# A change to a kernel

A Trainium2 kernel in Tile for eight cores. Each change is traced through the code before it is run; then its result is given, and at the end why.

## The inputs

From the reference program:

~~~python
D_MODEL = 2048
BATCH = 1
SEQ = 512
DEPTH = 1
CHUNK = 64
SSM_WIDTH = D_MODEL // 2
SSM_GROUP = 16
SSM_GROUPS = SSM_WIDTH // SSM_GROUP
SSM_STATE = 64
SSM_DT_MIN = 0.001
SSM_DT_MAX = 0.1
GDN_HEADS = 8
GDN_DK = 128
GDN_DV = 128
GDN_KDIM = GDN_HEADS * GDN_DK
GDN_VDIM = GDN_HEADS * GDN_DV
GDN_CONV_CH = 2 * GDN_KDIM + GDN_VDIM
CONV_WIDTH = 4
GDN_DT_MIN = 0.001
GDN_DT_MAX = 0.1
GDN_A_MAX = 16.0
FFN_HIDDEN = -(-8 * D_MODEL // (3 * 256)) * 256
IN_SIZES = (SSM_WIDTH, GDN_KDIM, GDN_KDIM, GDN_VDIM, GDN_VDIM, GDN_HEADS, GDN_HEADS, D_MODEL, D_MODEL)
PROJ_IN = sum(IN_SIZES)
DEEPNORM_ALPHA = (2 * DEPTH) ** 0.25
DEEPNORM_BETA = (8 * DEPTH) ** -0.25
LN_EPS = 1e-5
NORM_EPS = 1e-6
kernel_name = 'hybrid_s5_gdn_deepnorm_adaln'
_first_inputs = setup_float32
_narrow_inputs = setup_float32
~~~

The reference program's inputs, by name, type and shape, before any split over the cores:

~~~text
x: bfloat16 [1, 512, 2048]
c: bfloat16 [1, 2048]
w_ada: bfloat16 [1, 2048, 12288]
b_ada: bfloat16 [1, 12288]
w_in: bfloat16 [1, 2048, 9232]
ssm_lam_re: bfloat16 [1, 64, 64]
ssm_lam_im: bfloat16 [1, 64, 64]
ssm_log_dt: bfloat16 [1, 64]
ssm_b_re: bfloat16 [1, 64, 64, 16]
ssm_b_im: bfloat16 [1, 64, 64, 16]
ssm_c_re: bfloat16 [1, 64, 16, 64]
ssm_c_im: bfloat16 [1, 64, 16, 64]
ssm_d: bfloat16 [1, 1024]
ssm_w_glu: bfloat16 [1, 1024, 1024]
ssm_b_glu: bfloat16 [1, 1024]
gdn_conv_w: bfloat16 [1, 4, 3072]
gdn_a_log: bfloat16 [1, 8]
gdn_dt_bias: bfloat16 [1, 8]
gdn_norm_w: bfloat16 [1, 128]
w_up_ssm: bfloat16 [1, 1024, 2048]
w_up_gdn: bfloat16 [1, 1024, 2048]
w_mix_out: bfloat16 [1, 2048, 2048]
ln1_g: bfloat16 [1, 2048]
ln1_b: bfloat16 [1, 2048]
ffn_w_in: bfloat16 [1, 2048, 11264]
ffn_w_out: bfloat16 [1, 5632, 2048]
ln2_g: bfloat16 [1, 2048]
ln2_b: bfloat16 [1, 2048]
~~~

## The kernel

This version passes the check below. Parts that the changes do not touch are left out, as marked.

~~~python
import numpy as np
import ml_dtypes
import concourse.bass as bass
from concourse import mybir
from concourse.kernels.custom_comms.mesh import tile_mesh_einops_device
BF = mybir.dt.bfloat16
I32 = mybir.dt.int32
F32 = mybir.dt.float32
AF = mybir.ActivationFunctionType
OP = mybir.AluOpType
RG = [list(range(8))]
ALPHA = 2.0 ** 0.25
LN_EPS = 1e-5
def input_shard_spec():
    s8 = ("core_a", "core_b", "hbm")
    return {
        "ssm_lam_re": (None, s8, None), "ssm_lam_im": (None, s8, None), "ssm_log_dt": (None, s8),
        "ssm_b_re": (None, s8, None, None), "ssm_b_im": (None, s8, None, None),
        "ssm_c_re": (None, s8, None, None), "ssm_c_im": (None, s8, None, None),
        "ssm_d": (None, s8), "ssm_w_glu": (None, None, s8), "ssm_b_glu": (None, s8),
        "gdn_a_log": (None, s8), "gdn_dt_bias": (None, s8),
        "w_up_ssm": (None, None, s8), "w_up_gdn": (None, None, s8), "w_mix_out": (None, s8, None),
        "ffn_w_out": (None, s8, None),
    }
def _constants():
    i = np.arange(128)
    ident = np.eye(128)
    negm = np.where(i[None, :] >= i[:, None], 0.0, -1e30)
    levels = []
# ... lines 30 to 40 left out
    for o in range(8):
        sel8[o, o::8] = 1.0
    cb = np.concatenate([ident, swap, negm, bd, wide, sel8] + levels, axis=1)
    U = (i[:, None] <= i[None, :]).astype(np.float32)
    gm = ((i[:, None] // 16) == np.arange(8)[None, :]).astype(np.float32)
    sg1 = np.where(i < 64, 1.0, -1.0)[:, None]
    pair = ((i[:, None] // 8) == (i[None, :] // 8)).astype(np.float32) / 8
    mult = np.tile(np.concatenate([np.arange(64), np.arange(9)])[None, :], (128, 1))
    cf = np.concatenate([gm, sg1, -sg1, mult, U, pair], axis=1).astype(np.float32)
    return cb.astype(ml_dtypes.bfloat16), cf
def kernel(tc, ins, outs):
    nc = tc.nc
    pid = nc.partition_id()
    A, G = nc.scalar, nc.gpsimd
    out = outs[0]
# ... lines 56 to 60 left out
    def act(o, i, f, bias=0.0, scale=1.0):
        return A.activation(o, i, f, bias=bias, scale=scale)
    def tt(o, a, b, op, eng=None):
        return (eng or V).tensor_tensor(out=o, in0=a, in1=b, op=op)
    def ts(o, a, s1, op0, s2=None, op1=None, eng=None):
        kw = {} if op1 is None else {"op1": op1}
        return (eng or V).tensor_scalar(out=o, in0=a, scalar1=s1, scalar2=s2, op0=op0, **kw)
    def stt(o, a, s, b, op0, op1):
        return V.scalar_tensor_tensor(out=o, in0=a, scalar=s, in1=b, op0=op0, op1=op1)
    def after(inst, first):
        tc.add_manual_dep(inst.ins, first.ins.name,
                          mybir.DependencyInfo(mybir.DependencyClass.Sync, mybir.DependencyReason.DATA), reason="order of loads")
    def follow(inst, first):
        tc.add_manual_dep(inst.ins, first.ins.name,
                          mybir.DependencyInfo(mybir.DependencyClass.NoSync, mybir.DependencyReason.DATA), reason="order of issue")
    class Ordered:
        on, last = False, None
        def chain(self, i):
            if self.on and self.last is not None:
                follow(i, self.last)
            self.last = i
            return i
        def matmul(self, *a, **k):
            return self.chain(nc.tensor.matmul(*a, **k))
        def transpose(self, *a, **k):
            return self.chain(nc.tensor.transpose(*a, **k))
    T = Ordered()
    class OrderedVector:
        on, last = False, None
        def __getattr__(self, name):
            f = getattr(nc.vector, name)
            def call(*a, **k):
                i = f(*a, **k)
                if self.on:
                    if self.last is not None:
                        follow(i, self.last)
                    self.last = i
                return i
            return call
    V = OrderedVector()
    with tc.sbuf_pool(name="cst", bufs=1) as cp, tc.sbuf_pool(name="one", bufs=1) as sp, \
# ... lines 102 to 105 left out
        def big():
            return pb.tile([128, 512], F32, name="big")
        def fill():
            return pf.tile([128, 512], F32, name="fill")
        misc = pmi.tile([128, 512], F32, name="misc")
        def sm(dt=F32):
            return pm.tile([128, 512 if dt == F32 else 1024], dt, name="sm" if dt == F32 else "smb", tag="sm")
        def S16(i, name):
            return p16.tile([128, 8192], BF, name=name, tag=f"s{i}")
        def S8(i, name):
            return p16.tile([128, 4096], BF, name=name, tag=f"s{i}")
        def S4(i, name):
            return p4.tile([128, 2048], BF, name=name, tag=f"q{i}")
        A.preload_act_table_set("natural_log_exp_and_others")
        xs = S4(0, "xs")[0:64, :]
        nc.sync.dma_start(out=xs, in_=x_in[bass.ds(pid * 64, 64), :])
        ada_src = ins["w_ada"][0].rearrange("(p k) (j x) -> p k j x", p=128, j=6)
        ada = [None] * 3
        def load_ada(q, slot):
            ada[q] = S16(slot, "ada")[:].rearrange("p (k x) -> p k x", k=16)
            return [nc.sync.dma_start(out=ada[q][:, :, j * 256:(j + 1) * 256],
                                      in_=ada_src[:, :, 2 * q + j, bass.ds(pid * 256, 256)]) for j in range(2)]
        c_t = sp.tile([128, 16], BF, name="c_t")
        idt = cp.tile([128, 256], BF, name="idt")
# ... lines 130 to 132 left out
        cb = cp.tile([128, cb_np.shape[1] - 256], BF, name="cb")
        ident = idt[:, 0:128]
        swapm = idt[:, 128:256]
        negm = cb[:, 0:128]
# ... lines 137 to 140 left out
        cf = cp.tile([128, cf_np.shape[1]], F32, name="cf")
        gmask = cf[:, 0:8]
        sg1 = cf[:, 8:9]
        sg2 = cf[:, 9:10]
        mult = cf[:, 10:83]
        U = cf[:, 83:211]
        pairm = cf[:, 211:339]
        rows = sp.tile([11, 384], BF, name="rows")
        V.memset(rows[:], 0.0)
        nc.sync.dma_start(out=rows[0:6, 0:256], in_=ins["b_ada"][0].rearrange("(j x) -> j x", j=6)[:, bass.ds(pid * 256, 256)])
        nc.sync.dma_start(out=rows[6:7, 0:128], in_=ins["gdn_norm_w"][0:1, :])
        nc.sync.dma_start(out=rows[6:7, 128:256], in_=ins["ssm_b_glu"][0:1, :])
        nc.sync.dma_start(out=rows[6:7, 256:384], in_=ins["ssm_d"][0:1, :])
        nc.sync.dma_start(out=rows[7:11, :].rearrange("k (s c) -> k s c", s=3),
                          in_=ins["gdn_conv_w"][0].rearrange("k (s x) -> k s x", s=3)[:, :, bass.ds(pid * 128, 128)])
        nc.sync.dma_start(out=cf[:, 0:83], in_=cf_d[:, 0:83])
        W = ins["w_in"][0].rearrange("(k p) c -> p k c", p=128)
        wqu = S16(4, "wqkvu")
        wqkv = wqu[:, 0:6144].rearrange("p (s k c) -> p s k c", s=3, k=16)
        wu = wqu[:, 6144:8192].rearrange("p (k c) -> p k c", k=16)
        nc.sync.dma_start(out=wqkv[:, 1, 0:4], in_=W[:, 0:4, bass.ds(pid * 128 + 2048, 128)])
        alog = sp.tile([128, 2], BF, name="alog")
        ldt = sp.tile([128, 8], BF, name="ldt")
        lam8 = sp.tile([8, 2, 128], BF, name="lam8")
        b1 = sp.tile([128, 8, 16], BF, name="b1")
        cc1 = sp.tile([128, 128], BF, name="cc1")
        G.dma_start(out=ldt[:], in_=ins["ssm_log_dt"][0:1, :].to_broadcast([128, 8]))
        for s, nm in enumerate(("ssm_lam_re", "ssm_lam_im")):
            G.dma_start(out=lam8[:, s, 0:64], in_=ins[nm][0])
        G.dma_start(out=b1[0:64], in_=ins["ssm_b_re"][0].rearrange("g p h -> p g h"))
        G.dma_start(out=b1[64:128], in_=ins["ssm_b_im"][0].rearrange("g p h -> p g h"))
        G.dma_start(out=cc1[:, 0:64], in_=ins["ssm_c_re"][0].rearrange("g o p -> (g o) p"))
        G.dma_start(out=cc1[:, 64:128], in_=ins["ssm_c_im"][0].rearrange("g o p -> (g o) p"))
        G.dma_start(out=alog[:, 0:1], in_=ins["gdn_a_log"][0:1, :].to_broadcast([128, 1]))
        G.dma_start(out=alog[:, 1:2], in_=ins["gdn_dt_bias"][0:1, :].to_broadcast([128, 1]))
        epst = cp.tile([128, 5], F32, name="epst")
# ... lines 177 to 181 left out
        onesb = cp.tile([128, 1], BF, name="onesb")
        V.memset(onesb[:], 1.0)
        c128 = cp.tile([128, 128], BF, name="c128")
        V.memset(c128[:], 1.0 / 128)
        c13 = cp.tile([128, 128], BF, name="c13")
        V.memset(c13[:], 2.0 ** -13)
        onesf = cp.tile([128, 128], F32, name="onesf")
        V.memset(onesf[:], 1.0)
        st = sp.tile([64, 4, 6], F32, name="st")
        for k in range(4):
            V.bn_stats(out=st[:, k, :], in_=xs[:, k * 512:(k + 1) * 512])
        mv = sp.tile([64, 2], F32, name="mv")
        V.bn_aggr(out=mv[:], in_=st[:].rearrange("p a b -> p (a b)"))
        rs1 = sp.tile([64, 1], F32, name="rs1")
# ... lines 196 to 198 left out
        ts(xh, xs, mv[:, 0:1], OP.subtract, rs1[:], OP.mult)
        psx = sm(BF)
        for k in range(16):
            T.transpose(psx[:, k * 64:(k + 1) * 64], xh[:, k * 128:(k + 1) * 128], ident[0:64, 0:64])
        xT = sp.tile([128, 1024], BF, name="xT")
        V.tensor_copy(xT[:, 0:1024], psx[:])
        xmodt = sp.tile([128, 4], F32, name="xmod")
        xmod = xmodt[:]
        xga = p16.tile([128, 8192], BF, name="xg", tag="s3")[:].rearrange("p (r f) -> p r f", r=8)
        tile_mesh_einops_device(tc, xga.bitcast(F32), xT[:].bitcast(F32), repeat="R p f -> S p R f", replica_groups=RG)
        cs_f = sp.tile([128, 16], F32, name="cs_f")
# ... lines 210 to 213 left out
        cs = sp.tile([128, 16], BF, name="cs")
        tt(cs[:], cs_f[:], c_t[:], OP.mult)
        psr = sm(BF)
        for b in range(3):
            psr_last = T.transpose(psr[:, b * 12:b * 12 + 11], rows[:, b * 128:(b + 1) * 128], ident[0:11, 0:11])
        cols = sp.tile([128, 3, 11], F32, name="cols")
        V.tensor_copy(cols[:], psr[:, 0:36].rearrange("p (b j) -> p b j", b=3)[:, :, 0:11])
        mods = sp.tile([128, 6, 2], F32, name="mods")
        mod_mm = []
        def mod_part(q):
            pmod = misc[:, 32 + 4 * q:36 + 4 * q]
            for j in range(2):
                for b in range(2):
                    o = j * 2 + b
                    for k in range(16):
                        mod_mm.append(T.matmul(pmod[:, o:o + 1], lhsT=ada[q][:, k, j * 256 + b * 128:j * 256 + (b + 1) * 128],
                                 rhs=cs[:, k:k + 1], start=(k == 0), stop=(k == 15)))
            return tt(mods[:, 2 * q:2 * q + 2, :], pmod[:, 0:4].rearrange("p (j b) -> p j b", j=2),
               cols[:, 0:2, 2 * q:2 * q + 2].rearrange("p b j -> p j b"), OP.add)
# ... lines 233 to 235 left out
        modgt = sp.tile([128, 8, 4], F32, name="modg")
        modg = modgt[:]
        tile_mesh_einops_device(tc, modg, xmod, repeat="R p f -> S p R f", replica_groups=RG, stream="part")
        sc1 = sp.tile([128, 8, 2], F32, name="sc1")
        ts(sc1[:], modg[:, :, 2:4], 1.0, OP.add)
        h = S16(6, "h")[:].rearrange("p (k t) -> p k t", k=16)
        for k in range(16):
            r, b = k // 2, k % 2
            o = h[:, k, :].rearrange("p (r t) -> p r t", r=8)
            if k % 3 == 2:
                h_act = act(o, xg[:, :, k, :], AF.Identity, bias=modg[:, r, b:b + 1], scale=sc1[:, r, b:b + 1])
            else:
                h_last = ts(o, xg[:, :, k, :], sc1[:, r, b:b + 1], OP.mult, modg[:, r, b:b + 1], OP.add)
        prev = [first, first]
        def load(o, i, window=0):
            d = nc.sync.dma_start(out=o, in_=i)
            after(d, prev[-window] if window else first)
            if window:
                prev.append(d)
        wba16 = sp.tile([128, 16, 16], BF, name="wba16")
        load(wqkv[:, 1, 4:8], W[:, 4:8, bass.ds(pid * 128 + 2048, 128)])
        load(wqkv[:, 1, 8:16], W[:, 8:16, bass.ds(pid * 128 + 2048, 128)])
        load(wba16[:], W[:, :, 5120:5136])
        load(wu, W[:, :, bass.ds(pid * 128, 128)])
        load(cb[:], cb_d[:, 256:])
        load(cf[:, 83:], cf_d[:, 83:])
        load(wqkv[:, 0], W[:, :, bass.ds(pid * 128 + 1024, 128)])
        wv = S4(2, "wv")[:].rearrange("p (k c) -> p k c", k=16)
        load(wv, W[:, :, bass.ds(pid * 128 + 3072, 128)])
        with tc.sbuf_pool(name="k2", bufs=1) as p2, tc.sbuf_pool(name="k1", bufs=1) as p1:
            cnt = [0]
            def K2(name, dt=BF, tag=None):
                return p2.tile([128, 1024 if dt == BF else 512], dt, name=name, tag=tag or name)
            def K1(name, tag=None, bufs=1):
                return p1.tile([128, 512], BF, name=name, tag=tag or name, bufs=bufs)
            V.tensor_copy(lam8[:, :, 64:128], lam8[:, :, 0:64])
            pb2 = sm()
            T.matmul(pb2[:, 0:128], lhsT=swapm, rhs=b1[:].rearrange("p g h -> p (g h)"), start=True, stop=True)
            b2 = sp.tile([128, 8, 16], BF, name="b2")
            V.tensor_copy(b2[:].rearrange("p g h -> p (g h)"), pb2[:, 0:128])
            plam = sm(BF)
            for s in range(2):
                plam_last = T.transpose(plam[:, s * 8:(s + 1) * 8], lam8[:, s, :], ident[0:8, 0:8])
            pC = sm()
            T.matmul(pC[:, 0:128], lhsT=cc1[:], rhs=ident, start=True, stop=True)
            pc_last = T.matmul(pC[:, 128:256], lhsT=cc1[:], rhs=swapm, start=True, stop=True)
            pwarm = fill()
            for k in range(14):
                w_ = T.matmul(pwarm[:], lhsT=ident, rhs=xT[:, 0:512], start=True, stop=True)
                if k == 0:
                    follow(w_, psr_last)
# ... lines 287 to 289 left out
            lam = sp.tile([128, 2, 8], F32, name="lam")
            V.tensor_copy(lam[:].rearrange("p a b -> p (a b)"), plam[:, 0:16])
            lr, li = lam[:, 0, :], lam[:, 1, :]
            def t8(nm, n=8):
                return sp.tile([128, n], F32, name=nm)
# ... lines 295 to 300 left out
            MAGIC = 12582912.0
# ... lines 302 to 305 left out
            ts(th[:], th[:], 3.1415925, OP.min, -3.1415925, OP.max)
            tmp1 = K2("tmp1", F32)
            tmp2 = K2("tmp2", F32)
            def cmul(oR, oI, aR, aI, bR, bI, eng=None):
                n = 1
# ... lines 311 to 328 left out
            def reduce(t, k, behind=None):
                ts(k, t, float(1 / (2 * np.pi)), OP.mult, MAGIC, OP.add)
                ts(k, k, -MAGIC, OP.add)
                r_ = stt(t, k, -6.28125, t, OP.mult, OP.add)
                if behind is not None:
                    follow(r_, behind)
                stt(t, k, -0.0019353071795864769, t, OP.mult, OP.add)
                ts(t, t, 3.1415925, OP.min, -3.1415925, OP.max)
# ... lines 337 to 341 left out
            for t, lo, n in ((th8, 0, 64), (th, 64, 9)):
                tt(ang[:, lo * 8:(lo + n) * 8].rearrange("p (g c) -> p g c", g=8), t[:].unsqueeze(2).to_broadcast([128, 8, n]),
                   mult[:, lo:lo + n].unsqueeze(1).to_broadcast([128, 8, n]), OP.mult)
            reduce(ang, akk, h_last)
            ml = sp.tile([128, 8, 9], F32, name="ml")
            tt(ml[:], lrd[:].unsqueeze(2).to_broadcast([128, 8, 9]), mult[:, 64:73].unsqueeze(1).to_broadcast([128, 8, 9]), OP.mult)
            act(ml[:], ml[:], AF.Exp)
            last_exp = act(mag8[:], lrd[:], AF.Exp, scale=8.0)
            sil = A.preload_act_table_set("silu_and_others")
            follow(sil, last_exp)
            follow(sil, h_act)
            follow(act(sn, ang, AF.Sin), sil)
            act(akk, ang, AF.Abs)
            follow(act(cs_, akk, AF.Sin, bias=epst[:, 3:4], scale=-1.0), sil)
            with tc.issue_after(h_last.ins):
                ts(sn, sn, sg2, OP.mult)
                ER, EI = sp.tile([128, 8, 64], F32, name="ER"), sp.tile([128, 8, 64], F32, name="EI")
                fl = lambda t: t[:].rearrange("p g c -> p (g c)")
                A.copy(fl(ER), cs_[:, 0:512])
                A.copy(fl(EI), sn[:, 0:512])
                PR = sp.tile([128, 8, 9], F32, name="PR")
                PI = sp.tile([128, 8, 9], F32, name="PI")
                tt(fl(PR), cs_[:, 512:584], fl(ml), OP.mult)
                tt(fl(PI), sn[:, 512:584], fl(ml), OP.mult)
                nr, nli, den, tden = t8("nr"), t8("nli"), t8("den"), t8("tden")
                ts(nr[:], PR[:, :, 1], -1.0, OP.add)
                ts(nli[:], li, sg1, OP.mult)
                tt(den[:], lr, lr, OP.mult)
                tt(tden[:], li, li, OP.mult)
                tt(den[:], den[:], tden[:], OP.add)
                V.reciprocal(den[:], den[:])
                fR, fI = t8("fR"), t8("fI")
                cmul(fR[:], fI[:], nr[:], PI[:, :, 1], lr, nli[:])
                tt(fR[:], fR[:], den[:], OP.mult)
                tt(fI[:], fI[:], den[:], OP.mult)
                GR = sp.tile([128, 8, 8], F32, name="GR")
                GI = sp.tile([128, 8, 8], F32, name="GI")
                fb = lambda f: f[:].unsqueeze(2).to_broadcast([128, 8, 8])
                cmul(GR[:], GI[:], PR[:, :, 0:8], PI[:, :, 0:8], fb(fR), fb(fI))
                ext = K2("ext")[:].rearrange("p (t g h) -> p t g h", t=8, g=8)
                e1, e2, ca1, ca2 = (stm[i // 2][:, 2048 * (i % 2):2048 * (i % 2 + 1)].bitcast(F32).rearrange("p (t g h) -> p t g h", t=8, g=8)
                                    for i in range(4))
                gb = lambda t: t[:].rearrange("p g t -> p t g").unsqueeze(3).to_broadcast([128, 8, 8, 16])
                bb = lambda t: t[:].unsqueeze(1).to_broadcast([128, 8, 8, 16])
                e1_i = tt(e1, gb(GR), bb(b1), OP.mult, G)
                tt(e2, gb(GI), bb(b2), OP.mult)
                tt(ext, e1, e2, OP.add)
                Cs = sp.tile([128, 2, 128], BF, name="Cs")
                ts(Cs[:].rearrange("p a b -> p (a b)"), pC[:, 0:256], sg1, OP.mult)
            CAz = S16(2, "CAz")[:].rearrange("p (g t m) -> p g t m", g=8, t=8)
            G.memset(CAz, 0.0)
            pb_ = lambda t: t[:, :, 1:9].unsqueeze(3).to_broadcast([128, 8, 8, 16])
            cbv = lambda q: Cs[:, q, :].rearrange("p (g o) -> p g o", g=8).unsqueeze(2).to_broadcast([128, 8, 8, 16])
            follow(tt(ca1, pb_(PR), cbv(0), OP.mult, G), e1_i)
            tt(ca2, pb_(PI), cbv(1), OP.mult, G)
            for g in range(8):
                tt(CAz[:, g, :, g * 16:(g + 1) * 16], ca1[:, g], ca2[:, g], OP.add, G)
            m8t = K2("m8t", F32)[:].rearrange("p (g c) -> p g c", g=8)
            G.tensor_copy(m8t, mag8[:].unsqueeze(2).to_broadcast([128, 8, 64]))
            G.memset(m8t[:, :, 0:1], 0.0)
            wz = S4(0, "wz")[:].rearrange("p (k c) -> p k c", k=16)
            load(wz, W[:, :, bass.ds(pid * 128 + 4096, 128)])
            for i in load_ada(1, 3):
                after(i, first)
            wum = S16(7, "wupmix")
            wup = wum[:, 0:4096].rearrange("p (s k c) -> p s k c", s=2, k=8)
            wmix = wum[:, 4096:8192].rearrange("p (k c) -> p k c", k=2)
            wglu = sp.tile([128, 8, 128], BF, name="wglu")
            load(wglu[:], ins["ssm_w_glu"][0].rearrange("(k p) c -> p k c", p=128))
            wg = []
            for s in range(2):
                wg.append(S8(f"5{s}", "wg")[:].rearrange("p (k x) -> p k x", k=16))
                load(wg[s], W[:, :, bass.ds(pid * 256 + 5136 + 2048 * s, 256)])
            wba = sp.tile([128, 16, 2], BF, name="wba")
            with tc.issue_after(h_last.ins):
                V.tensor_copy(wba[:], wba16[:].rearrange("p k (s c) -> p k s c", s=2)[:, :, :, bass.ds(pid, 1)].rearrange("p k s c -> p k (s c)"))
            def proj(lhs, ps=big):
                p = ps()
                for k in range(16):
                    T.matmul(p[:], lhsT=lhs(k), rhs=h[:, k, :], start=(k == 0), stop=(k == 15))
                return p
            gd = S16(0, "gdn")
            dg = gd[:, 0:1536].rearrange("p (a b) -> p a b", a=12)
            pad = gd[:, 1536:1536 + 1548].rearrange("p (a b) -> p a b", a=3)
            MLT = gd[:, 3088:3088 + 3584].rearrange("p (l c d) -> p l c d", l=7, c=4)
            Z = gd[:, 6672:6672 + 1024].rearrange("p (c d) -> p c d", c=4)
            for s in range(3):
                for k in range(4):
                    col = cols[:, s, 7 + k:8 + k]
                    ts(dg[:, s * 4 + k, :], ident, col, OP.mult)
            V.memset(pad[:, :, 0:4], 0.0)
            qkvs = [K1("qs"), K1("ks"), K1("vs")]
            def projc(s):
                p = proj(lambda k: wqkv[:, s, k, :])
                A.copy(pad[:, s, 4:516], p[:])
            def conv(s):
                pc = big()
                for k in range(4):
                    T.matmul(pc[:], lhsT=dg[:, s * 4 + k, :], rhs=pad[:, s, k + 1:k + 513], start=(k == 0), stop=(k == 3))
                return act(qkvs[s][:], pc[:], AF.Silu)
            T.on = True
            projc(1)
            pba = misc[:, 0:8]
            for t in range(4):
                for k in range(16):
                    T.matmul(pba[:, t * 2:t * 2 + 2], lhsT=h[:, k, t * 128:(t + 1) * 128], rhs=wba[:, k, :],
                             start=(k == 0), stop=(k == 15))
            silu_k = conv(1)
            pu = proj(lambda k: wu[:, k, :], fill)
            uT = K1("uT", "a")
            A.copy(uT[:], pu[:])
            ba = sp.tile([128, 4, 2], F32, name="ba")
            V.tensor_copy(ba[:].rearrange("p a b -> p (a b)"), pba[:, 0:8])
            qs, ks, vs = qkvs[0][:], qkvs[1][:], qkvs[2][:]
            def t4(nm):
                return sp.tile([128, 4], F32, name=nm)
            bl, al = ba[:, :, 0], ba[:, :, 1]
            lnexp = A.preload_act_table_set("natural_log_exp_and_others")
            follow(lnexp, silu_k)
            beta = t4("beta")
            ts(beta[:], bl, -1.0, OP.mult, 80.0, OP.min)
            follow(act(beta[:], beta[:], AF.Exp), lnexp)
            ts(beta[:], beta[:], 1.0, OP.add)
            V.reciprocal(beta[:], beta[:])
            alf = sp.tile([128, 2], F32, name="alf")
            with tc.issue_after(h_last.ins):
                V.tensor_copy(alf[:], alog[:])
            xa, xb, gt = t4("xa"), t4("xb"), t4("gt")
            ts(xa[:], al, alf[:, 1:2], OP.add)
            follow(act(xb[:], xa[:], AF.Abs), lnexp)
            follow(act(xb[:], xb[:], AF.Exp, scale=-1.0), lnexp)
            act(xb[:], xb[:], AF.Ln, bias=1.0)
            stt(xa[:], xa[:], 0.0, xb[:], OP.max, OP.add)
            nea = sp.tile([128, 1], F32, name="nea")
            follow(act(nea[:], alf[:, 0:1], AF.Exp), lnexp)
            ts(gt[:], xa[:], nea[:], OP.mult, -1.0, OP.mult)
            sqk = K1("sqk")
            act(sqk[:], ks, AF.Square)
            pk = misc[:, 16:28]
            for c in range(4):
                T.matmul(pk[:, c:c + 1], lhsT=sqk[:, c * 128:(c + 1) * 128], rhs=onesb[:], start=True, stop=True)
            T.matmul(pk[:, 4:8], lhsT=U, rhs=gt[:], start=True, stop=True)
            T.matmul(pk[:, 8:12], lhsT=onesf[:], rhs=gt[:], start=True, stop=True)
            lnk, rk, Gc, cj, eG, gtot, kdec, bcol, wcol = (t4(n) for n in ("lnk", "rk", "Gc", "cj", "eG", "gtot", "kdec", "bcol", "wcol"))
            act(lnk[:], pk[:, 0:4], AF.Ln, bias=epst[:, 1:2])
            act(rk[:], lnk[:], AF.Exp, scale=-0.5)
            V.tensor_copy(Gc[:], pk[:, 4:8])
            stt(cj[:], lnk[:], -0.5, Gc[:], OP.mult, OP.subtract)
            act(eG[:], Gc[:], AF.Exp)
            tt(kdec[:], pk[:, 8:12], Gc[:], OP.subtract)
            act(kdec[:], kdec[:], AF.Exp)
            tt(kdec[:], kdec[:], rk[:], OP.mult)
            act(gtot[:], pk[:, 8:12], AF.Exp)
            tt(bcol[:], beta[:], rk[:], OP.mult)
            tt(wcol[:], bcol[:], eG[:], OP.mult)
            bcb = sp.tile([128, 4], BF, name="bcb")
            V.tensor_copy(bcb[:], bcol[:])
            eGb = sp.tile([128, 4], BF, name="eGb")
            V.tensor_copy(eGb[:], eG[:])
            prA = sm()
            for c in range(4):
                o = prA[:, c * 128:(c + 1) * 128]
                T.matmul(o, lhsT=gt[:, c:c + 1].to_broadcast([128, 128]), rhs=U, start=True, stop=False)
                T.matmul(o, lhsT=ident, rhs=negm, start=False, stop=True)
            dta = K1("dta")
            for c in range(4):
                dta_last = act(dta[:, c * 128:(c + 1) * 128], prA[:, c * 128:(c + 1) * 128], AF.Exp, bias=cj[:, c:c + 1])
            projc(0)
            pB = sm()
            for c in range(4):
                T.matmul(pB[:, c * 128:(c + 1) * 128], lhsT=bcb[:, c:c + 1].to_broadcast([128, 128]), rhs=ident, start=True, stop=True)
            kbT = K1("kbT")
            tt(kbT[:], ks, pB[:], OP.mult)
            pKK = sm()
            for c in range(4):
                s_ = slice(c * 128, (c + 1) * 128)
                T.matmul(pKK[:, s_], lhsT=ks[:, s_], rhs=kbT[:, s_], start=True, stop=True)
            MT = K1("MT")[:].rearrange("p (c d) -> p c d", c=4)
            tt(MT.rearrange("p a b -> p (a b)"), pKK[:], dta[:], OP.mult)
            pW = sm(BF)
            for t in range(8):
                T.transpose(pW[:, t * 128:(t + 1) * 128], ext[:, t].rearrange("p g h -> p (g h)"), ident)
            WB = K2("WB")[:].rearrange("p (t m) -> p t m", t=8)
            V.tensor_copy(WB.rearrange("p a b -> p (a b)"), pW[:])
            WBm = S16(1, "WBm")[:].rearrange("p (g t m) -> p g t m", g=8, t=8)
            for g in range(8):
                wb_last = ts(WBm[:, g], WB, gmask[:, g:g + 1], OP.mult)
            TTm = [[None, None], [None, None]]
            def evac(g, o, p, add=None):
                if g:
                    A.copy(o, p)
                elif add is None:
                    V.tensor_copy(o, p)
                else:
                    tt(o, p, add, OP.add)
            tt(MLT[:, 0], MT, lvl[0].unsqueeze(1).to_broadcast([128, 4, 128]), OP.mult)
            for g in range(2):
                cur = K1("TTm", bufs=4)[:].rearrange("p (s c d) -> p s c d", s=2, c=2)
                tt(cur[:, 0], MLT[:, 0, 2 * g:2 * g + 2], ident.unsqueeze(1).to_broadcast([128, 2, 128]), OP.add)
                p0 = sm()
                for c in range(2):
                    T.matmul(p0[:, c * 128:(c + 1) * 128], lhsT=cur[:, 0, c], rhs=ident, start=True, stop=True)
                evac(g, cur[:, 1], p0[:, 0:256].rearrange("p (c d) -> p c d", c=2))
                TTm[g] = cur
            follow(conv(0), dta_last)
            Kbd = K2("Kbd")[:].rearrange("p (t m) -> p t m", t=8)
            for q in range(2):
                pK = sm()
                for t in range(4):
                    T.matmul(pK[:, t * 128:(t + 1) * 128], lhsT=ext[:, 4 * q + t].rearrange("p g h -> p (g h)"),
                             rhs=Cs[:, 0, :], start=True, stop=True)
                tt(Kbd[:, 4 * q:4 * q + 4, :], pK[:].rearrange("p (t m) -> p t m", t=4),
                   bdm.unsqueeze(1).to_broadcast([128, 4, 128]), OP.mult)
            stt(Kbd[:, 0, :], ident, cols[:, 2, 6:7], Kbd[:, 0, :], OP.mult, OP.add)
            for i in load_ada(2, 4):
                after(i, first)
            gts = S4(4, "gts")[:].rearrange("p (x a b) -> p x a b", x=2, a=4)
            zs = K2("zs", F32)
            work, tables = [], []
            def z_units():
                p = fill()
                for k in range(16):
                    T.matmul(p[:], lhsT=wz[:, k, :], rhs=h[:, k, :], start=(k == 0), stop=(k == 15))
                    if k % 2 and k < 15:
                        yield
                work.append(act(zs[:], p[:], AF.Silu))
                ts(zs[:], zs[:], cols[:, 0, 6:7], OP.mult, 2.0, OP.mult)
                yield
            def gate_units(X):
                for s in range(2):
                    for m in range(2):
                        p = fill()
                        for k in range(16):
                            T.matmul(p[:, 0:256], lhsT=wg[s][:, k, m * 128:(m + 1) * 128], rhs=h[:, k, X * 256:(X + 1) * 256],
                                     start=(k == 0), stop=(k == 15))
                            if k % 4 == 3 and k < 15:
                                yield
                        work.append(act(gts[:, X, s * 2 + m, :], p[:, 0:256], AF.Tanh, scale=0.5))
                        if tables:
                            follow(work[-1], tables[-1])
                        yield
            def v_units():
                p = fill()
                for k in range(16):
                    T.matmul(p[:], lhsT=wv[:, k, :], rhs=h[:, k, :], start=(k == 0), stop=(k == 15))
                    if k % 2:
                        yield
                A.copy(pad[:, 2, 4:516], p[:])
                yield
                pc = fill()
                for k in range(4):
                    T.matmul(pc[:], lhsT=dg[:, 8 + k, :], rhs=pad[:, 2, k + 1:k + 513], start=(k == 0), stop=(k == 3))
                act(qkvs[2][:], pc[:], AF.Silu)
                yield
            fills = [v_units(), z_units(), gate_units(0)]
            def F(n):
                while n and fills:
                    try:
                        next(fills[0])
                        n -= 1
                    except StopIteration:
                        fills.pop(0)
# ... lines 604 to 606 left out
            for g in range(8):
                for j in range(8):
                    s1_last = T.matmul(pS1[:, g * 64:(g + 1) * 64], lhsT=WBm[:, g, 7 - j, :], rhs=uv[:, :, j], start=(j == 0), stop=(j == 7))
            ERf, EIf = fl(ER), fl(EI)
            s1b = p1.tile([128, 520], BF, name="s1b", tag="b")[:, 0:512]
            A.copy(s1b, pS1[:])
            F(1)
            pS2 = big()
            T.matmul(pS2[:], lhsT=swapm, rhs=s1b, start=True, stop=True)
            r1 = K2("r1", F32, tag="tmp1")
            r2 = K2("r2", F32, tag="tmp2")
            r1_first = tt(r1[:], pS1[:], ERf, OP.mult)
            tt(r2[:], pS2[:], EIf, OP.mult)
            tt(r1[:], r1[:], r2[:], OP.subtract)
            wsc = p1.tile([128, 520], BF, name="wsc", tag="c")[:, 0:512]
# ... lines 622 to 624 left out
            pS3 = pm.tile([128, 512], F32, name="pS3", tag="sm")
# ... lines 626 to 628 left out
            b4 = lambda t: t[:].unsqueeze(2).to_broadcast([128, 4, 128])
            pkt = sm(BF)
            for c in range(4):
                s_ = slice(c * 128, (c + 1) * 128)
                T.transpose(pkt[:, s_], ks[:, s_], ident)
            pYs = big()
            yv = pYs[:].rearrange("p (c i) -> p c i", i=8)
# ... lines 636 to 642 left out
            X = p1.tile([128, 520], BF, name="X", tag="b")[:, 0:512].rearrange("p (g c) -> p g c", g=8)
# ... lines 644 to 649 left out
            zt = p1.tile([128, 520], BF, name="zt", tag="c")
# ... lines 651 to 654 left out
            act(sqq[:], qs, AF.Square, scale=1.024)
            pE = sm()
            for c in range(4):
                T.matmul(pE[:, c * 128:(c + 1) * 128], lhsT=eGb[:, c:c + 1].to_broadcast([128, 128]), rhs=ident, start=True, stop=True)
            qd = K1("qd")
            tt(qd[:], qs, pE[:], OP.mult)
            pQK = pb.tile([128, 512], F32, name="pQK", tag="big")
# ... lines 662 to 669 left out
            upin = p16.tile([128, 8256], BF, name="upin", tag="s2")
            ysg = upin[:, 0:4160].rearrange("p (r f) -> p r f", r=8)
            ygg = upin[:, 4160:8256].rearrange("p (r f) -> p r f", r=8)
            zg = S16(1, "zg")[:, 0:4160].rearrange("p (r f) -> p r f", r=8)
            tile_mesh_einops_device(tc, zg.bitcast(F32), zt[:].bitcast(F32), repeat="R p f -> S p R f", replica_groups=RG)
            gvb = sp.tile([128, 2, 16], BF, name="gvb")
            shf = sp.tile([128, 16], F32, name="shf")
            scf = sp.tile([128, 16], F32, name="scf")
# ... lines 678 to 686 left out
            xres = q1[:, 0:1024].rearrange("p (a c) -> p a c", a=4)
            load(xres, x_in.rearrange("(a p t) (o c) -> p (t o) a c", a=4, p=8, o=8)[bass.ds(pid, 1)].rearrange("p q a c -> (p q) a c"))
            lnr = gfrow[0:8, 0:1024]
            for s, nm in enumerate(("ln1_g", "ln1_b", "ln2_g", "ln2_b")):
# ... lines 691 to 693 left out
            def row_units():
                def gate_row(s, src, f, row):
                    if src is not None:
                        ts(gvb[:, s, :].rearrange("p (r b) -> p r b", r=8), src, f / ALPHA, OP.mult)
                    for q in range(4):
                        p = (big, sm)[q % 2 if s else 0]()
                        for k in range(4):
                            T.matmul(p[:, k * 128:(k + 1) * 128], lhsT=gvb[:, s, 4 * q + k:4 * q + k + 1].to_broadcast([128, 128]), rhs=ident,
                                     start=True, stop=True)
                        A.copy(row[:, q * 512:(q + 1) * 512], p[:])
                        if q % 2:
                            yield
# ... lines 706 to 708 left out
                for q in range(2):
                    p = big()
                    T.matmul(p[:], lhsT=sel8, rhs=lnr[:, q * 512:(q + 1) * 512], start=True, stop=True)
                    A.copy(lnc[:, q * 512:(q + 1) * 512], p[:])
                yield
                yield from gate_row(1, None, 1.0, gfrow)
            def glu():
                pgl = big()
                for r in range(8):
                    glu_last = T.matmul(pgl[:], lhsT=wglu[:, r, :], rhs=zg[:, r, 0:512], start=(r == 0), stop=(r == 7))
                hbg = sp.tile([128, 1], F32, name="hbg")
                ts(hbg[:], cols[:, 1, 6:7], 0.5, OP.mult)
                sgl = K1("sgl", "a")
                follow(act(sgl[:], pgl[:], AF.Tanh, bias=hbg[:], scale=0.5), silu2)
                ys = p1.tile([128, 520], BF, name="ys", tag="b")
                stt(ys[:, 0:512], sgl[:], 1.0, zt[:, 0:512], OP.add, OP.mult)
                V.tensor_copy(ys[:, 512:520].bitcast(F32), mods[:, 4:6, :].rearrange("p j b -> p (j b)"))
                tile_mesh_einops_device(tc, ysg.bitcast(F32), ys[:].bitcast(F32), repeat="R p f -> S p R f", replica_groups=RG)
            for l in range(1, 7):
                Ys = [None, None]
                for g in range(2):
                    pY = sm()
                    for c in range(2):
                        T.matmul(pY[:, c * 128:(c + 1) * 128], lhsT=MLT[:, l, 2 * g + c, :], rhs=TTm[g][:, 1, c], start=True, stop=True)
                    Ys[g] = K1("Y", bufs=2)
                    evac(g, Ys[g][:, 0:256], pY[:, 0:256])
                if l == 1:
                    mod_part(2)
                else:
                    F(1)
                for g in range(2):
                    pT = sm()
                    old = TTm[g]
                    n = 2 if l < 6 else 1
                    for s_ in range(n):
                        for c in range(2):
                            o = pT[:, s_ * 256 + c * 128:s_ * 256 + (c + 1) * 128]
                            y = Ys[g][:, c * 128:(c + 1) * 128]
                            if g:
                                T.matmul(o, lhsT=ident, rhs=old[:, s_, c], start=True, stop=False)
                            if s_ == 0:
                                T.matmul(o, lhsT=y, rhs=old[:, 0, c], start=(g == 0), stop=True)
                            else:
                                last_mm = T.matmul(o, lhsT=old[:, 0, c], rhs=y, start=(g == 0), stop=True)
                    cur = K1("TTm", bufs=4)
# ... lines 754 to 761 left out
                elif l > 3:
                    F(1 if l < 6 else 2)
                    next(rows_)
                if l == 4:
                    pvt = pb.tile([128, 1024], BF, name="bigb", tag="big")
                    for c in range(4):
                        T.transpose(pvt[:, c * 128:(c + 1) * 128], vs[:, c * 128:(c + 1) * 128], ident)
                    tt(Z[:, :, 0:128], r4(pvt), b4(beta), OP.mult)
            lnexp2 = A.preload_act_table_set("natural_log_exp_and_others")
            for w in work:
                follow(lnexp2, w)
            n_work = len(work)
            uw = K2("uw")[:].rearrange("p (c d) -> p c d", c=4)
            for q in range(2):
                puw = sm()
                for c2 in range(2):
                    c = q * 2 + c2
                    T.matmul(puw[:, c2 * 256:(c2 + 1) * 256], lhsT=TTm[q][:, 0, c2], rhs=Z[:, c, :], start=True, stop=True)
                (A.copy if q else V.tensor_copy)(uw[:, 2 * q:2 * q + 2, :].rearrange("p a b -> p (a b)"), puw[:])
            F(3)
            u_ = lambda c: uw[:, c, 0:128]
            w_ = lambda c: uw[:, c, 128:256]
            pA = sm()
            for c in (1, 2):
                T.matmul(pA[:, c * 128:(c + 1) * 128], lhsT=w_(c), rhs=kt[:, c, :], start=True, stop=True)
            AcT = K1("AcT", "kbT")[:].rearrange("p (c d) -> p c d", c=4)
            for c in (1, 2):
                stt(AcT[:, c, :], ident, gtot[:, c:c + 1], pA[:, c * 128:(c + 1) * 128], OP.mult, OP.subtract)
            pQ = sm()
            for c in (1, 2, 3):
                T.matmul(pQ[:, c * 128:(c + 1) * 128], lhsT=w_(c), rhs=attT[:, c * 128:(c + 1) * 128], start=True, stop=True)
# ... lines 793 to 795 left out
            S = [None]
            pO = sm()
            for c in range(4):
                s_ = slice(c * 128, (c + 1) * 128)
# ... lines 800 to 802 left out
                if c < 3:
                    pS = sm()
                    T.matmul(pS[:, 0:128], lhsT=kt[:, c, :], rhs=u_(c), start=True, stop=(c == 0))
                    if c > 0:
                        T.matmul(pS[:, 0:128], lhsT=AcT[:, c, :], rhs=S[c][:], start=False, stop=True)
                    Sn = sp.tile([128, 128], BF, name=f"S{c}")
# ... lines 809 to 813 left out
            follow(sq_i, lnexp2)
            yo = K2("yo", F32)
            yo_i = tt(yo[:], pO[:], zs[:], OP.mult)
            F(1)
            pN = sm()
            T.matmul(pN[:], lhsT=c128[:], rhs=sqo[:], start=True, stop=False)
            T.matmul(pN[:], lhsT=c13[:], rhs=sqq[:], start=False, stop=True)
            rso = K2("rso", F32, tag="uw")
            follow(act(rso[:], pN[:], AF.Ln, bias=epst[:, 2:3]), lnexp2)
            rso_exp = act(rso[:], rso[:], AF.Exp, scale=-0.5)
# ... lines 824 to 831 left out
        with tc.sbuf_pool(name="late", bufs=1, reuse_waits="tile") as lp:
            def LT(name, p, n, dt=BF, tag=None, bufs=1):
                return lp.tile([p, n], dt, name=name, tag=tag or name, bufs=bufs)
            FW = ins["ffn_w_in"][0].rearrange("(k p) c -> p k c", p=128)
            wf = [None] * 3
            wf[2] = S16(3, "wf")[:].rearrange("p (k c) -> p k c", k=16)
            wf[1] = S16(1, "wf")[:].rearrange("p (k c) -> p k c", k=16)
            wf[0] = S16(4, "wf")[:].rearrange("p (k c) -> p k c", k=16)
            for j in range(2):
                for k in range(0, 16, 8):
                    load(wf[2][:, k:k + 8, j * 192:(j + 1) * 192], FW[:, k:k + 8, bass.ds(pid * 704 + 5632 * j + 512, 192)], window=2)
            for k in range(0, 16, 4):
                load(wf[0][:, k:k + 4], FW[:, k:k + 4, bass.ds(pid * 704, 512)], window=2)
            for k in range(0, 16, 4):
                load(wf[1][:, k:k + 4], FW[:, k:k + 4, bass.ds(pid * 704 + 5632, 512)], window=1)
            woa = S16(0, "woa")[:].rearrange("p (k c) -> p k c", k=4)
            for k in range(4):
                load(woa[:, k], ins["ffn_w_out"][0, k * 128:(k + 1) * 128, :], window=2)
            def up_ssm(X):
                p = big()
                o = LT("m0", 128, 512, F32, bufs=2)
                for m in range(2):
                    for r in range(8):
                        T.matmul(p[:, m * 256:(m + 1) * 256], lhsT=wup[:, 0, r, m * 128:(m + 1) * 128],
                                 rhs=ysg[:, r, X * 256:(X + 1) * 256], start=(r == 0), stop=(r == 7))
                yield
                stt(o[:], gts[:, X, 0:2, :].rearrange("p a b -> p (a b)"), 1.0, p[:], OP.add, OP.mult)
                yield o[:].rearrange("p (m f) -> p m f", m=2)
# ... lines 860 to 890 left out
            def exchange(lhs, rhs, nk, grow, direct):
                part = LT("part", 128, 2048, bufs=2)
                land = LT("land", 128, 2048) if direct else LT("red", 128, 256, bufs=4)
                for n in range(4):
                    p = (big, fill)[n % 2]()
# ... lines 896 to 900 left out
                    elif n % 2:
                        V.tensor_copy(part[:, s_], p[:])
                    else:
                        A.copy(part[:, s_], p[:])
                    if direct and nk > 2 and n == 1:
                        tile_mesh_einops_device(tc, land[:, 0:1024], part[:, 0:1024], rearrange="R (S t) c -> S (R t) c", replica_groups=RG, stream="half")
                    if n < 3:
                        yield
                if direct:
                    c_ = slice(1024 if nk > 2 else 0, 2048)
                    tile_mesh_einops_device(tc, land[:, c_], part[:, c_], rearrange="R (S t) c -> S (R t) c", replica_groups=RG, stream="part")
                else:
                    tile_mesh_einops_device(tc, land[:], part[:], reduce="R (S t) (o c) -> S (t o) c", op=OP.add,
                                            sizes={"o": 8}, replica_groups=RG, stream="part")
                yield land
            def summed(land, resid, direct):
                if direct:
                    p = sm()[:, 0:256]
                    for o in range(8):
                        T.matmul(p, lhsT=wide[:, 7 - o:135 - o], rhs=land[:, o * 256:(o + 1) * 256], start=(o == 0), stop=False)
                    T.matmul(p, lhsT=ident, rhs=resid, start=False, stop=True)
                    return p
                v = LT("vsum", 128, 256, F32, bufs=3)
                tt(v[:], land[:], resid, OP.add)
                return v[:]
# ... lines 926 to 957 left out
            def norm_gain(src, o, st_, g):
                mu, r = st_
                xn = LT("xn", 128, 256, F32, bufs=2)
                stt(xn[:], src, mu, g[:, 0], OP.subtract, OP.mult)
                stt(o, xn[:], r, g[:, 1], OP.mult, OP.add)
            x1t = S4(0, "x1")[:, 0:1024].rearrange("p (a c) -> p a c", a=4)
            h2t = [None] * 4
            def chain(a, land):
# ... lines 966 to 973 left out
                yield
                pt = sm(BF)
                for j in range(2):
                    T.transpose(pt[:, j * 128:(j + 1) * 128], xh2[:, j * 128:(j + 1) * 128], ident)
                hf = LT("hf", 128, 256, F32, bufs=2)
                hs = LT("hs", 128, 256, bufs=2)
# ... lines 980 to 985 left out
            def mix(a, mg):
                b = (a % 2) * 128
                return exchange(lambda k: mg[:, k, b:b + 128], lambda k, n: wmix[:, k, n], 2, None, a == 0)
            def run(g):
                for r in g:
                    pass
                return r
            mgs = []
            lands = [None] * 4
            def mixed(a):
                lands[a] = run(mix(a, mgs[a // 2]))
# ... lines 997 to 1010 left out
            F(4)
            h2x = S16(2, "h2g")
            next(c[0])
            run(merged(1))
            mixed(2)
            mixed(3)
            next(c[1])
            wobh = S16(6, "wobh")
            hid = wobh[:, 4096:7168].rearrange("p (a k f) -> p a k f", a=4, k=6)
            load(hid[64:128, :, 5, :], zero_d[:, 0:512].rearrange("p (a f) -> p a f", a=4), window=1)
# ... lines 1021 to 1028 left out
                def cols_in(p, wt, c0):
                    for k in range(16):
                        T.matmul(p, lhsT=wt[:, k, c0:c0 + 128], rhs=h2[:, :, k % 2, k // 2, :], start=(k == 0), stop=(k == 15))
# ... lines 1032 to 1054 left out
            def finish(a, land):
                ps = summed(land, x1t[:, a], a == 3)
                fob = LT("hs", 128, 256, bufs=2)
                st_ = []
                yield from stats(ps, LN_EPS / (ALPHA * ALPHA), st_, lnexp3 if a == 3 else None)
                norm_gain(ps, fob[:], st_, ln[1])
                fin = finw[:, a * 2048:(a + 1) * 2048].rearrange("p (r c) -> p r c", r=8)
                tile_mesh_einops_device(tc, fin, fob[:], repeat="R p f -> S p R f", replica_groups=RG, stream="fin")
                nc.sync.dma_start(out=out[0, a * 128:(a + 1) * 128, :].rearrange("(r t) (o c) -> (t o) r c", r=8, o=8), in_=fin)
            finw = S16(7, "fin")
            def weave(g, marks):
                for u in range(15):
                    for other in marks.get(u, ()):
                        next(other, None)
                    r = next(g)
                return r
# ... lines 1071 to 1074 left out
            for a in range(1, 4):
                f = finish(a - 1, lf)
                lf = weave(ffn(a), {1: [c[2]], 3: [c[3]], 4: [c[2]], 6: [c[3]], 9: [f], 11: [f]} if a == 1
                           else {1: [c[3]], 4: [c[3]], 7: [f], 9: [f]})
            lnexp3 = A.preload_act_table_set("natural_log_exp_and_others")
            follow(lnexp3, silus[-1])
# ... lines 1081 to 1084 left out
~~~

## The check

Each version is built for the chip and then run in the instruction-level simulator with its race detector on. The run must end, and the outputs must be finite and agree with the reference within bounds. A version can fail by a data race, a semaphore race, a deadlock, NaN or inf, wrong values, a read of memory that it has not written, or a refusal by the build. The simulator fills memory that was never written with NaN and refuses most reads of bytes that still belong to an earlier tile. Tile gives a tile its slot at its first write; tiles of one tag take their slots in the order in which the code first writes them, while other ready work may be reordered; a deadlock over slots is found when the kernel is built.

## Change 1, to the kernel above

~~~diff
--- before.py
+++ after.py
@@ -414,7 +414,7 @@
                 load(wg[s], W[:, :, bass.ds(pid * 256 + 5136 + 2048 * s, 256)])
             wba = sp.tile([128, 16, 2], BF, name="wba")
             with tc.issue_after(h_last.ins):
-                V.tensor_copy(wba[:], wba16[:].rearrange("p k (s c) -> p k s c", s=2)[:, :, :, bass.ds(pid, 1)].rearrange("p k s c -> p k (s c)"))
+                G.tensor_copy(wba[:], wba16[:].rearrange("p k (s c) -> p k s c", s=2)[:, :, :, bass.ds(pid, 1)].rearrange("p k s c -> p k (s c)"))
             def proj(lhs, ps=big):
                 p = ps()
                 for k in range(16):
@@ -433,7 +433,7 @@
             qkvs = [K1("qs"), K1("ks"), K1("vs")]
             def projc(s):
                 p = proj(lambda k: wqkv[:, s, k, :])
-                A.copy(pad[:, s, 4:516], p[:])
+                (G.tensor_copy if s == 1 else A.copy)(pad[:, s, 4:516], p[:])
             def conv(s):
                 pc = big()
                 for k in range(4):
@@ -498,6 +498,14 @@
             V.tensor_copy(bcb[:], bcol[:])
             eGb = sp.tile([128, 4], BF, name="eGb")
             V.tensor_copy(eGb[:], eG[:])
+            pW = sm(BF)
+            for t in range(8):
+                T.transpose(pW[:, t * 128:(t + 1) * 128], ext[:, t].rearrange("p g h -> p (g h)"), ident)
+            WB = K2("WB")[:].rearrange("p (t m) -> p t m", t=8)
+            V.tensor_copy(WB.rearrange("p a b -> p (a b)"), pW[:])
+            WBm = S16(1, "WBm")[:].rearrange("p (g t m) -> p g t m", g=8, t=8)
+            for g in range(8):
+                wb_last = ts(WBm[:, g], WB, gmask[:, g:g + 1], OP.mult)
             prA = sm()
             for c in range(4):
                 o = prA[:, c * 128:(c + 1) * 128]
@@ -506,7 +514,6 @@
             dta = K1("dta")
             for c in range(4):
                 dta_last = act(dta[:, c * 128:(c + 1) * 128], prA[:, c * 128:(c + 1) * 128], AF.Exp, bias=cj[:, c:c + 1])
-            projc(0)
             pB = sm()
             for c in range(4):
                 T.matmul(pB[:, c * 128:(c + 1) * 128], lhsT=bcb[:, c:c + 1].to_broadcast([128, 128]), rhs=ident, start=True, stop=True)
@@ -516,16 +523,9 @@
             for c in range(4):
                 s_ = slice(c * 128, (c + 1) * 128)
                 T.matmul(pKK[:, s_], lhsT=ks[:, s_], rhs=kbT[:, s_], start=True, stop=True)
+            projc(0)
             MT = K1("MT")[:].rearrange("p (c d) -> p c d", c=4)
             tt(MT.rearrange("p a b -> p (a b)"), pKK[:], dta[:], OP.mult)
-            pW = sm(BF)
-            for t in range(8):
-                T.transpose(pW[:, t * 128:(t + 1) * 128], ext[:, t].rearrange("p g h -> p (g h)"), ident)
-            WB = K2("WB")[:].rearrange("p (t m) -> p t m", t=8)
-            V.tensor_copy(WB.rearrange("p a b -> p (a b)"), pW[:])
-            WBm = S16(1, "WBm")[:].rearrange("p (g t m) -> p g t m", g=8, t=8)
-            for g in range(8):
-                wb_last = ts(WBm[:, g], WB, gmask[:, g:g + 1], OP.mult)
             TTm = [[None, None], [None, None]]
             def evac(g, o, p, add=None):
                 if g:
~~~

### Trace

1. The hunks in order.
 - Hunk 1: the copy that writes `wba` (SBUF, [128, 16, 2] BF) from `wba16` at a `pid` offset moves from `V` to `G`, still inside `tc.issue_after(h_last.ins)`.
 - Hunk 2: in `projc`, the copy from `p[:]` to `pad[:, s, 4:516]` becomes `G.tensor_copy` for s == 1 and stays `A.copy` for other s.
 - Hunk 3: the block for `pW` (tag "sm"), `WB` and `WBm` (tag "s1") is inserted after `eGb` and before `prA`.
 - Hunk 4: `projc(0)` is removed from after `dta`.
 - Hunk 5: `projc(0)` is placed after the `pKK` matmuls, and the old `pW`/`WB`/`WBm` block is removed.

2. Hunk 1, operands. `wba16 = sp.tile([128, 16, 16], BF, ...)` and `wba = sp.tile([128, 16, 2], BF, ...)` both come from `sp`, opened by `tc.sbuf_pool(name="one", bufs=1)`. Source and destination are SBUF, which `G` may touch. The source view splits 16 columns as s=2, c=8, and takes one c, so 16 x 2 values go to 16 x 2: shapes agree.

3. Hunk 1, order. `load(wba16[:], W[:, :, 5120:5136])` writes all of `wba16` earlier, and Tile derives the wait of the copy from that tile access. The `pba` matmuls read `wba[:, k, :]` afterwards and get a wait on `G` in place of `V`. Does `issue_after` still act? It adds edges only on the engine of `h_last`, which is the vector engine, so the `G` copy simply gets none. That edge ordered issue rather than data; the data dependencies remain. This hunk closes on the tracked tiles.

4. Hunk 2, memory of the source. `projc(1)` calls `p = proj(lambda k: wqkv[:, s, k, :])` with the default `ps=big`. `big()` returns `pb.tile([128, 512], F32, name="big")`. The pool opening for `pb` is left out, but `proj` writes the tile with `T.matmul(p[:], lhsT=lhs(k), rhs=h[:, k, :], start=(k == 0), stop=(k == 15))`, for k = 0, a middle k = 7 and k = 15. TensorE has no SBUF write port and writes only PSUM, so `p` is PSUM; its 512 F32 columns are 2 KiB, exactly one bank.

5. Hunk 2, engine. The call sequence is `T.on = True` and then `projc(1)`, so s == 1 occurs unconditionally. The expression `(G.tensor_copy if s == 1 else A.copy)(pad[:, s, 4:516], p[:])` then selects `G.tensor_copy` with `G = nc.gpsimd`. Its input is the PSUM tile of step 4. The Trainium skill, on its PSUM page, states that GpSimd has no PSUM read or write port and that a GpSimd op with a PSUM operand fails the back end's BIR verifier. Does anything reroute the instruction? The engine is named explicitly through `nc.gpsimd`, not `nc.any`, so no engine choice is left to Tile. The instruction is illegal on every schedule.

6. Hunk 2, other calls. `projc(0)` has s == 0 and takes `A.copy`, which may read PSUM. The v path writes `pad[:, 2, 4:516]` by its own `A.copy`. The destination `pad` is part of `gd`, an SBUF tile, with 516 columns per s, so 4:516 fits. Only the s == 1 source is illegal.

7. Hunk 3, inputs. `ext` is written by `tt(ext, e1, e2, OP.add)`, well above. `ident` is `idt[:, 0:128]` and `gmask` is `cf[:, 0:8]`, loaded by `cf[:, 0:83]`. Trips t = 0, 4, 7 of the transposes write columns 0:128, 512:640 and 896:1024 of a 1024-wide BF tile: 2 KiB, one bank. Trips g = 0, 4, 7 fill `WBm[:, g]` from `WB`. Every operand exists at the new place.

8. Hunk 3, slots. `pW` now takes an "sm" slot before `prA` rather than after `pKK`. Its release needs only `V.tensor_copy(WB..., pW[:])`, whose inputs are those transposes. Nothing in that chain depends on `prA`, so no circular wait appears. `WBm` keeps its place before `zg`; no other printed first write of "s1" lies in the crossed span.

9. Hunks 4 and 5. `projc(0)` needs `wqkv[:, 0]` and `h`, and its output `pad[:, 0]` is first read by `conv(0)`, under `follow(conv(0), dta_last)`, which stays later. The "big" order remains `projc(0)` then `conv(0)`. `kbT` and `pKK` read `ks` and `bcb`, not the q projection, so they are free to precede it.

10. Weighing. The reorderings and the `wba` copy show no fault. The `pad` copy for s == 1 gives a GpSimd instruction a PSUM source, which is certain and is met at the build, before any simulated step. The forecast is a refusal by the build.

Verdict before the run: the build refuses it (chance of passing: 2 in 100).

### Result

The version was refused by the build.

~~~text
ValueError: I-515 (InstTensorCopy): ins[0], tensor 'big_498', is in PSUM, which the Pool engine (nc.gpsimd) cannot read or write, and the compiler refuses it. Issue this instruction on nc.vector or nc.scalar, or give it a tensor in SBUF
~~~

## Trying a fix

Step 5 found this fault: `(G.tensor_copy if s == 1 else A.copy)` makes `projc(1)` issue I-515, an InstTensorCopy on nc.gpsimd. Its ins[0], `big_498`, is the PSUM tile `p` returned by `proj`. The copy needs an engine that reads PSUM, and `A.copy` already serves the other s.

~~~diff
--- before.py
+++ after.py
@@ -434,5 +434,5 @@
             def projc(s):
                 p = proj(lambda k: wqkv[:, s, k, :])
-                (G.tensor_copy if s == 1 else A.copy)(pad[:, s, 4:516], p[:])
+                A.copy(pad[:, s, 4:516], p[:])
             def conv(s):
                 pc = big()
~~~

With `A.copy` for every s, no printed Pool instruction has a PSUM operand: the `wba` copy stays on `G` with both sides in SBUF. What remains is the earlier `pW` block and the later `projc(0)`, whose operands exist there. The risk is a circular wait between the ordered TensorE or vector chain and the slots of "sm", "s1" or "big", hidden so far by the refusal. The printed lines show none, so a pass is likely. Chance of passing: 85 in 100.

The patched version passed the check.

The pass confirms that the Pool read of PSUM was the only fault the check met. The patch cures it for the check; the patched version was not run on a chip. It takes back the move of the s == 1 copy off ScalarE, and keeps the other hunks, which no run tested alone. VectorE, which elsewhere evacuates PSUM by `V.tensor_copy(xT[:, 0:1024], psx[:])`, is another engine allowed to read it.

## Why change 1 failed

The rule that decides the case stands in the message and in the Trainium skill's PSUM page, which agree: GpSimd has no access to PSUM, so a tile that a matmul writes cannot be an operand of an instruction on `G`. Before the change, `A.copy` protected the line, because ScalarE may read PSUM. The copy into `wba` may move to `G`, since its source `wba16` and its destination `wba` both lie in SBUF.

On a chip. The build refuses this version, so no program exists and nothing reaches a chip.

The trace in hindsight. The forecast was right, and by the real cause: step 5 decided it, resting on step 4's proof that `p` is PSUM.

Step 3 holds: `h_last` comes from `ts` with its default engine `V`, so `issue_after` gives the `G` copy no edge.

Step 8 rested partly on left-out lines for the "s1" order and the "sm" pool. The pass of the patched version, which keeps the `wba` copy on `G` and the moved `pW` block and `projc(0)`, bears out together, for the check, the verdicts of steps 3, 7, 8 and 9 that these hunks bring no fault.

To carry over. When a copy is moved to `nc.gpsimd`, trace each operand, source and destination, back to its pool and writer: the build refuses any PSUM tile on that engine, and a tile that a matmul or a TensorE transpose writes is in PSUM.
